# A change to a kernel

A Trainium2 kernel in raw Bass. Each change is traced through the code before it is run; then its result is given, and at the end why.

## The inputs

From the reference program:

~~~python
D_MODEL = 1024
BATCH = 1
SEQ = 512
DEPTH = 2
N_A = DEPTH // 2
N_B = DEPTH - N_A
HG_DK = 128
HG_HEADS = D_MODEL // HG_DK
HG_DV = D_MODEL // HG_HEADS
HG_WIDTH = HG_HEADS * HG_DK
HG_VWIDTH = HG_HEADS * HG_DV
HG_CHUNK = 64
ATT_HD = 64
ATT_QH = D_MODEL // ATT_HD
ATT_KVH = 4
ATT_G = ATT_QH // ATT_KVH
WINDOW = 128
FFN_HIDDEN = -(-8 * D_MODEL // (3 * 256)) * 256
PLE_DIM = 256
DEEPNORM_ALPHA = (2.0 * DEPTH) ** 0.25
DEEPNORM_BETA = (8.0 * DEPTH) ** -0.25
LN_EPS = 1e-5
RMS_EPS = 1e-6
kernel_name = 'yoco_hgrn2_swa_sink_alibi_deepnorm'
_drawn_inputs = setup_inputs
def setup_inputs(seed: int = 0) -> dict:
    key = jax.random.key(seed)
    ks = jax.random.split(key, 24)
    D = D_MODEL
    nrm = lambda k, shape, scale: jax.random.normal(k, shape, jnp.float32) * scale
    kvd = ATT_KVH * ATT_HD
    qd = ATT_QH * ATT_HD
    return {
        'x': nrm(ks[0], (BATCH, SEQ, D), 1.0),
        'p': nrm(ks[1], (DEPTH, BATCH, SEQ, PLE_DIM), 1.0),
        'a_w_in': jnp.concatenate([
            nrm(ks[2], (N_A, D, 2 * HG_WIDTH), D ** -0.5),
            nrm(ks[3], (N_A, D, HG_VWIDTH), D ** -0.5 * DEEPNORM_BETA),
            nrm(ks[4], (N_A, D, HG_VWIDTH), D ** -0.5)], axis=-1),
        'a_lower_bound': nrm(ks[5], (N_A + 1, HG_WIDTH), 0.5),
        'a_norm_gain': 1.0 + nrm(ks[6], (N_A, HG_DV), 0.05),
        'a_w_out': nrm(ks[7], (N_A, HG_VWIDTH, D), HG_VWIDTH ** -0.5 * DEEPNORM_BETA),
        'kv_w': jnp.concatenate([
            nrm(ks[8], (D, kvd), D ** -0.5),
            nrm(ks[9], (D, kvd), D ** -0.5 * DEEPNORM_BETA)], axis=-1),
        'kv_b': nrm(ks[10], (2 * kvd,), 0.02),
        'b_w_q': nrm(ks[11], (N_B, D, qd), D ** -0.5),
        'b_b_q': nrm(ks[12], (N_B, qd), 0.02),
        'b_sinks': nrm(ks[13], (N_B, ATT_QH), 1.0),
        'b_w_out': nrm(ks[14], (N_B, qd, D), qd ** -0.5 * DEEPNORM_BETA),
        'b_b_out': nrm(ks[15], (N_B, D), 0.02),
        'ffn_w_gate_up': nrm(ks[16], (DEPTH, D, 2 * FFN_HIDDEN), D ** -0.5),
        'ffn_w_down': nrm(ks[17], (DEPTH, FFN_HIDDEN, D), FFN_HIDDEN ** -0.5 * DEEPNORM_BETA),
        'ple_w_up': nrm(ks[18], (DEPTH, PLE_DIM, D), PLE_DIM ** -0.5 * DEEPNORM_BETA),
        'ple_w_gate': nrm(ks[19], (DEPTH, D, D), D ** -0.5),
        'ple_b_gate': nrm(ks[20], (DEPTH, D), 0.02),
        'ln_gain': 1.0 + nrm(ks[21], (DEPTH, 3, D), 0.05),
        'ln_bias': nrm(ks[22], (DEPTH, 3, D), 0.02),
    }
def setup_inputs(seed=0):
    import zlib
    import numpy as np
    out = dict(_drawn_inputs(seed))
    spreads = {}
    factors = {'a_lower_bound': 4.652,
     'a_norm_gain': 5.055,
     'kv_b': 8.0,
     'b_b_q': 64.0,
     'b_sinks': 7.24,
     'b_b_out': 4.05,
     'ple_b_gate': 27.74}
    for name, (base, spread) in spreads.items():
        noise = np.random.default_rng([zlib.crc32(name.encode()), seed]).standard_normal(out[name].shape)
        drawn = base * np.exp(spread * noise) if base else spread * noise
        out[name] = __import__('jax').numpy.asarray(drawn.astype(out[name].dtype))
    for name, factor in factors.items():
        out[name] = (out[name] * factor).astype(out[name].dtype)
    return out
~~~

## The kernel

This version passes the check below. Parts that the changes do not touch are left out, as marked.

~~~python
from contextlib import ExitStack
import concourse.bass as bass
from concourse import mybir
F32 = mybir.dt.float32
F32R = mybir.dt.float32r
BF16 = mybir.dt.bfloat16
U16 = mybir.dt.uint16
ALU = mybir.AluOpType
ACT = mybir.ActivationFunctionType
AX_X = mybir.AxisListType.X
P = 128
def yoco_trunk(nc, x_in, p_in, a_w_in, a_lb, a_gain, a_w_out, kv_w, kv_b, w_q, b_q, sinks, w_o, b_o,
               w_gu, w_dn, w_up, w_gate, b_gate, ln_g, ln_b, out):
    S, D = x_in.shape[1:]
    NT = D // P
    TT = S // P
    HEADS = NT
    KVD = kv_w.shape[1] // 2
    KVH, HD = 4, 64
    G = D // HD // KVH
    QH = KVH * G
    WIN = P
    F = w_dn.shape[1]
    PT = w_up.shape[1] // P
    LAYERS = w_gu.shape[0]
    ALPHA = (2.0 * LAYERS) ** 0.25
    QSCALE = float(P) ** -0.5
    ASCALE = float(HD) ** -0.5
    LEVELS = P.bit_length() - 1
    FT = F // P
    PARTS = [8, 8, FT - 16]
    KMAX = NT + PT
    HALF = S // 2
    FAR = 1e30
    assert S == 512 and TT == 4 and NT == 8 and PARTS[2] % 2 == 0
    SPLIT_AT = {1: 4, 3: 5, 5: 6, 7: 7, 9: 8, 11: 9, 12: 10, 13: 11}
    OUT_AT = {13: [(0, [0, 1, 2])], 14: [(0, [3, 4])], 15: [(1, [0, 1, 2, 3, 4])],
              16: [(0, [5]), (1, [5]), (2, [0, 1, 2])], 17: [(2, [3, 4, 5]), (3, [0, 1, 2])], 18: [(3, [3])],
              19: [(3, [4]), (0, [6]), (1, [6]), (0, [7]), (1, [7]), (3, [5]), (2, [6]), (3, [6]), (2, [7]), (3, [7])]}
    RESULT = [(2 * hf + t, side) for hf in range(2) for side in range(2) for t in range(2)]
    R_HG = 0
    R_WO = R_HG + HEADS
    at = R_WO + NT // 4
    R_GU, R_DN, R_PLE = [], [], []
    for layer in range(LAYERS):
        if layer == 1:
            R_KV = at
            R_Q = R_KV + 1
            R_AO = R_Q + 2
# ... lines 50 to 58 left out
    ROUNDS = at
    M_HG, M_GU, M_AT = 0, [[8, 16, 24], [38, 46, 54]], 30
    with ExitStack() as ctx:
        def sb(name, shape, dt=F32):
            return ctx.enter_context(nc.sbuf_tensor(name, shape, dt))
        def sem(name):
            return ctx.enter_context(nc.semaphore(name))
        bank = ctx.enter_context(nc.psum_tensor("bank", [P, 8, S], F32))
# ... lines 67 to 77 left out
        ident = sb("ident", [P, P])
        ones_d = sb("ones_d", [P, P])
        ones_v = sb("ones_v", [P, P])
        vec = sb("vec", [P, 160])
        lbs = sb("lbs", [P, 3, HEADS])
        sink = sb("sink", [P, QH])
        stat = sb("stat", [P, 2, 5, TT])
        arena = sb("arena", [P, 12288])
        taken = [0]
        def carve(words):
            taken[0] += words
            assert taken[0] <= 12288
            return arena[:, taken[0] - words:taken[0]]
        q_t, f_t, k_raw, k_dec, q_dec, g_t = (carve(S) for _ in range(6))
# ... lines 92 to 109 left out
        q_s = [carve(S) for _ in range(2)]
        v_cols = p_t[0].rearrange("p b h t -> p (b h t)").rearrange("p (u t) -> p u t", u=2)
        taken[0] = shared
        sq = [carve(S) for _ in range(2)]
        act_t = [carve(S) for _ in range(2)]
        hid = [carve(S) for _ in range(2)]
        sum_y, sum_sq, mean, mean_sq, var, rstd = (carve(S) for _ in range(6))
        out_rows = arena[:, 0:TT * D].rearrange("p (t d) -> p t d", t=TT)
        C_G, C_B = 0, LAYERS * 3 * NT
        C_KV = 2 * LAYERS * 3 * NT
        C_BQ = C_KV + 2 * KVD // P
        C_BO = C_BQ + NT
        N_A = C_BO + NT
        C_PG = N_A
        C_LB = C_PG + LAYERS * NT
        C_NG = C_LB + 2 * NT
        N_ALL = C_NG + 1
# ... lines 127 to 138 left out
        x_f32, x_hi_ready, x_ready = sem("x_f32"), sem("x_hi_ready"), sem("x_ready")
# ... lines 140 to 149 left out
            sem(n) for n in ("o_squared", "o_copied", "o_mean_sq", "o_rms_r", "o_inv_r", "o_normed", "o_gated", "o_hi"))
        silu_r = [sem(f"silu{i}") for i in range(LAYERS)]
        hhi_r = [sem(f"hidden_hi{i}") for i in range(LAYERS)]
        gate_r = sem("ple_gate")
        biased = sem("ao_biased")
        y_r, sq_done, sumy_r, sumsq_r = (sem(n) for n in ("y_ready", "y_squared", "sum_y_r", "sum_sq_r"))
        stat_mm, mean_r, msq_r, var_r, std_r, rstd_r = (
            sem(n) for n in ("stat_mm", "mean_r", "mean_sq_r", "var_r", "std_r", "rstd_r"))
        cen_r, nrm_r = sem("centred"), sem("normed")
        half_done = sem("half_done")
        q_ok = sem("query_tile")
        up_r = sem("ple_last_product")
        k_w, k_ok, v_w, v_turn, v_ok = (sem(n) for n in ("k_biased", "k_both", "v_biased", "v_turned_b", "v_ok"))
        s_done, sc_r, mx_r, nmx_r, exp_r, den_r, rden_r, p_r = (
            sem(n) for n in ("scores_done", "scores_r", "max_r", "neg_max_r", "exp_r", "den_r", "rden_r", "p_r"))
        t_done, pta_r, ptb_r, pv_done, ohi_r = (sem(n) for n in ("p_turned", "pt_a", "pt_b", "pv_done", "att_hi"))
        fin_t, fin_c, stored = sem("out_turned"), sem("out_copied"), sem("stored")
        block = ctx.enter_context(nc.Block())
        def freed(r):
            return r - (HEADS - 1)
        def x_before(n):
            return NT + 2 * NT * n
        def bank_of(hf, u):
            return u if hf == 0 else 2 + u
        def half(hf):
            return slice(hf * HALF, (hf + 1) * HALF)
        def f32(ap):
            return ap.bitcast(F32)
        def second(ap, l):
            return ap.rearrange("p (b two r) -> p b two r", two=2, r=1 << l)[:, :, 1, :]
        def first(ap, l):
            return ap.rearrange("p (b two r) -> p b two r", two=2, r=1 << l)[:, :, 0, :]
        def totals(l, which):
            t = tot[l].rearrange("p (b two) -> p b two", two=2)[:, :, which:which + 1]
            return t.to_broadcast([P, S >> (l + 1), 1 << l])
        @block.sync
        def _(sp):
            def load(r, par, u, src, kt):
                s = 2 * par + u
                if not (isinstance(r, int) and r == 0):
                    sp.wait_ge(w_lo_ready, 4 * r + s - 3)
                sp.dma_start(w_raw[:, s, 0:kt * P].rearrange("p (k n) -> p k n", k=kt), src
                             ).then_inc(w_landed[s], 16)
            def tile_of(w, n, k0, kt):
                return w[k0 * P:(k0 + kt) * P, bass.ds(n, P)].rearrange("(k p) n -> p k n", p=P)
            def square(r, w):
                for i in range(2):
                    for s in range(4):
                        load(r + i, s // 2, s % 2, tile_of(w, (4 * i + s) * P, 0, NT), NT)
            def head_units(h):
                for s in range(4):
                    load(h, s // 2, s % 2, tile_of(a_w_in[0], s * D + h * P, 0, NT), NT)
            def rows(side):
                at_ = slice(side * S, (side + 1) * S)
                sp.dma_start(x_rows[:, :, at_], x_in[:, :, at_].rearrange("b (t p) d -> p (b t) d", p=P)
                             ).then_inc(rows_landed[side], 16)
            rows(0)
            for s in range(4):
# ... lines 208 to 287 left out
            def centre(n):
                for hf in range(2):
                    pool.wait_ge(mean_r, 2 * n + hf + 1)
                    for k in range(NT):
                        pool.tensor_tensor(x[:, k, half(hf)], x[:, k, half(hf)], mean[:, half(hf)], ALU.subtract
                                           ).then_inc(cen_r, 1)
            def keep(n):
                for k in range(NT):
                    c = C_B + NT * n + k
                    pool.wait_ge(x_ready, x_before(n) + NT + k + 1)
                    pool.tensor_tensor(x[:, k, :], x[:, k, :], vec[:, c:c + 1].to_broadcast([P, S]), ALU.add
                                       ).then_inc(x_kept, 1)
            def split_lo(r, kt):
                for s in (2, 3):
                    pool.wait_ge(w_hi_ready, 4 * r + s + 1)
                    pool.wait_ge(w_lo_ready, 4 * r + s)
                    pool.tensor_tensor(w_lo[:, s, 0:kt * P], w_raw[:, s, 0:kt * P], f32(w_hi[:, s, 0:kt * P]),
                                       ALU.subtract).then_inc(w_lo_ready, 1)
# ... lines 306 to 330 left out
        def _(act):
            def split_unit_hi(r, s, kt):
                act.wait_ge(w_landed[s], 16 * (r + 1))
                act.activation(w_hi[:, s, 0:kt * P], w_raw[:, s, 0:kt * P], ACT.Copy).then_inc(w_hi_ready, 1)
            def split_hi(r, par, kt):
                for u in range(2):
                    s = 2 * par + u
                    act.wait_ge(w_landed[s], 16 * (r + 1))
                    if kt > NT:
                        layer = R_PLE.index(r if r in R_PLE else r - 1)
                        act.wait_ge(up_landed[s], 16 * (2 * layer + r - R_PLE[layer] + 1))
                    if not (isinstance(r, int) and r == 0):
                        act.wait_ge(unit_done, 4 * r + 2 * par - 2)
                    act.activation(w_hi[:, s, 0:kt * P], w_raw[:, s, 0:kt * P], ACT.Copy).then_inc(w_hi_ready, 1)
# ... lines 345 to 366 left out
            def embedding_hi(layer):
                for k in range(PT):
                    act.wait_ge(turned, 1 + NT + PT * layer + k + 1)
                    act.activation(pe_hi[:, k, :], bank[:, 4 + k, :], ACT.Copy).then_inc(p_hi_ready, 1)
            def project(i):
                act.wait_ge(unit_done, 4 * i + 2)
                act.activation(s_q, bank[:, 0, :], ACT.Sigmoid).then_inc(sq_r, 1)
                act.activation(s_f, bank[:, 1, :], ACT.Sigmoid).then_inc(sf_r, 1)
                act.activation(s_n, bank[:, 1, :], ACT.Sigmoid, scale=-1.0).then_inc(sn_r, 1)
            def project_vg(i):
                act.wait_ge(unit_done, 4 * i + 4)
                act.activation(v_t, bank[:, 2, :], ACT.Copy).then_inc(vt_r, 1)
                act.activation(s_g, bank[:, 3, :], ACT.Sigmoid).then_inc(sg_r, 1)
            def keys(h):
                act.wait_ge(pe_kt, h + 1)
                act.activation(kd_row[:, :, :], bank[:, 6, 0:3 * P].rearrange("p (c k) -> p c k", c=3), ACT.Copy
                               ).then_inc(kt_r, 1)
            def readout(h):
                act.wait_ge(pe_o, h + 1)
                act.activation(o_sq, bank[:, 6, :], ACT.Square).then_inc(osq_r, 1)
                act.activation(o_row, bank[:, 6, :], ACT.Copy).then_inc(orow_r, 1)
                act.wait_ge(pe_ms, h + 1)
                act.activation(o_rms, bank[:, 7, :], ACT.Sqrt, bias=eps_rms).then_inc(rms_r, 1)
            def mixed(h):
                act.wait_ge(og_r, h + 1)
                act.activation(mid_hi[:, bass.ds(h, 1), :].rearrange("p a s -> p (a s)"), o_g, ACT.Copy
                               ).then_inc(oh_r, 1)
# ... lines 394 to 420 left out
            def squares(n, i, par):
                for u in range(2):
                    j = 4 * i + 2 * par + u
                    act.wait_ge(y_r, 10 * n + j + 1)
                    if j >= 2:
                        act.wait_ge(sumsq_r, 7 * n + max(1, j - 2))
                    act.activation(sq[u], x[:, j, :], ACT.Square).then_inc(sq_done, 1)
            def norm(n, r, next_kt, take=None):
                def square(hf, u):
                    if take is not None:
                        take(hf, u)
                    at_ = half(hf)
                    act.wait_ge(y_r, 10 * n + 5 + 2 * hf + u)
                    if hf == 0:
                        act.wait_ge(sumsq_r, 7 * n + 2 + u)
                    act.activation(sq[u % 2][:, at_], x[:, NT // 2 + u, at_], ACT.Square).then_inc(sq_done, 1)
                def mean_squared(hf):
                    act.wait_ge(stat_mm, 2 * n + hf + 1)
                    act.activation(mean[:, half(hf)], bank[:, 6 + hf, 0:HALF], ACT.Copy).then_inc(mean_r, 1)
                    act.activation(mean_sq[:, half(hf)], bank[:, 6 + hf, 0:HALF], ACT.Square).then_inc(msq_r, 1)
                def deviation(hf):
                    act.wait_ge(var_r, 4 * n + 2 * hf + 2)
                    act.activation(rstd[:, half(hf)], var[:, half(hf)], ACT.Sqrt).then_inc(std_r, 1)
                def apply(hf, ks):
                    for k in ks:
                        at_, c = half(hf), C_B + NT * n + k
                        act.wait_ge(nrm_r, 2 * NT * n + NT * hf + k + 1)
                        if n < 3 * LAYERS - 1:
                            act.activation(x_hi[:, k, at_], x[:, k, at_], ACT.Identity, bias=vec[:, c:c + 1]
                                           ).then_inc(x_hi_ready, 1)
                        else:
                            act.activation(x[:, k, at_], x[:, k, at_], ACT.Identity, bias=vec[:, c:c + 1]
                                           ).then_inc(x_f32, 1)
                square(0, 2)
                square(0, 3)
                act.activation(vec[0:1, N_ALL + 1 + n:N_ALL + 2 + n], eps_rms[0:1, :], ACT.Sqrt)
                mean_squared(0)
                square(1, 2)
                deviation(0)
                square(1, 3)
                apply(0, range(3))
                mean_squared(1)
                apply(0, range(3, 5))
                deviation(1)
                apply(0, range(5, NT - 1))
                if next_kt is not None:
                    split_hi(r + 1, 1, next_kt)
                apply(0, [NT - 1])
                apply(1, range(NT))
            def rounds(r0, n, kt, next_kt, take):
                for i in range(n):
                    if i:
                        split_hi(r0 + i, 1, kt)
                    take(i, 0)
                    split_hi(r0 + i + 1, 0, kt if i < n - 1 else next_kt)
                    take(i, 1)
            def last_rounds(r, kt, next_kt, take):
                take(0, 0)
                split_hi(r + 1, 0, kt)
                take(0, 1)
                split_hi(r + 1, 1, kt)
                take(1, 0)
                if next_kt is not None:
                    split_hi(r + 2, 0, next_kt)
            def hidden(layer, part, i, par):
                r = R_GU[layer][part] + i
                n = sum(PARTS[:part]) + 2 * i + par
                act.wait_ge(unit_done, 4 * r + 2 * par + 2)
                act.activation(act_t[par], bank[:, 2 * par, :], ACT.Silu).then_inc(silu_r[layer], 1)
                act.wait_ge(bank_free[par], freed(r + 1))
                act.activation(mid_hi[:, bass.ds(2 * i + par, 1), :].rearrange("p a s -> p (a s)"), hid[par],
                               ACT.Copy).then_inc(hhi_r[layer], 1)
            def last_pair(to, hf, u, r, n, func, bias):
                if hf == 0:
                    act.wait_ge(half_done, 2 * n + u - 1)
                else:
                    act.wait_ge(unit_done, 4 * r + u + 1)
                return act.activation(to[:, half(hf)], bank[:, bank_of(hf, u), 0:HALF], func, bias=bias)
# ... lines 499 to 510 left out
            for layer in range(LAYERS):
                if layer == 1:
                    act.wait_ge(unit_done, 4 * R_KV + 2)
                    act.wait_ge(far_ready, 1)
                    for u in range(2):
                        for side in range(2):
                            at_ = slice(HD * side, HD * side + HD)
                            ins = act.activation(k_pad[at_, 2 * u + side, WIN:], bank[at_, u, :], ACT.Identity,
                                                 bias=vec[at_, C_KV + u:C_KV + u + 1])
                            ins.then_inc(bank_free[0] if u and side else k_w, 1)
                    split_hi(R_Q, 0, NT)
                    act.wait_ge(unit_done, 4 * R_KV + 4)
# ... lines 523 to 559 left out
                    def bias_out(i, par):
                        for u in range(2):
                            j = 4 * i + 2 * par + u
                            act.wait_ge(unit_done, 4 * R_AO + 4 * i + 2 * par + 2)
                            if i or par:
                                act.wait_ge(y_r, 10 * 3 + j - 1)
                            act.activation(act_t[u], bank[:, 2 * par + u if j else 7, :], ACT.Identity,
                                           bias=vec[:, C_BO + j:C_BO + j + 1]).then_inc(biased, 1)
                    def bias_last(hf, u):
                        if hf == 0:
                            act.wait_ge(y_r, 10 * 3 + 3 + u)
                        c = C_BO + NT // 2 + u
                        last_pair(act_t[u % 2], hf, u, R_AO + 1, 3, ACT.Identity, vec[:, c:c + 1]
                                  ).then_inc(biased, 1)
# ... lines 574 to 586 left out
                    def gate_up(i, next_kt):
                        hidden(layer, part, i, 0)
                        split_hi(r + i + 1, 0, next_kt)
                        hidden(layer, part, i, 1)
                        split_hi(r + i + 1, 1, next_kt)
# ... lines 592 to 601 left out
                def embed(i, par):
                    gate(layer, i, par)
                    squares(3 * layer + 2, i, par)
                def gate_last(hf, u):
                    if hf == 0:
                        act.wait_ge(bank_free[0], freed(R_PLE[layer] + 2))
                    c = C_PG + NT * layer + NT // 2 + u
                    last_pair(act_t[u % 2], hf, u, R_PLE[layer] + 1, 3 * layer + 2, ACT.Sigmoid, vec[:, c:c + 1]
                              ).then_inc(gate_r, 1)
# ... lines 611 to 614 left out
        def _(dve):
            def split_unit_lo(r, s, kt):
                dve.wait_ge(w_hi_ready, 4 * r + s + 1)
                dve.tensor_tensor(w_lo[:, s, 0:kt * P], w_raw[:, s, 0:kt * P], f32(w_hi[:, s, 0:kt * P]),
                                  ALU.subtract).then_inc(w_lo_ready, 1)
            def split_lo(r, par, kt):
                for u in range(2):
                    split_unit_lo(r, 2 * par + u, kt)
# ... lines 623 to 637 left out
            def embedding_lo(layer):
                for k in range(PT):
                    dve.wait_ge(p_hi_ready, PT * layer + k + 1)
                    dve.tensor_tensor(pe_lo[:, k, :], bank[:, 4 + k, :], f32(pe_hi[:, k, :]), ALU.subtract
                                      ).then_inc(p_lo_ready, 1)
            dve.memset(a_mat, 0.0).then_inc(a_r, 1)
            def project(i):
                dve.wait_ge(sq_r, i + 1)
                dve.scalar_tensor_tensor(q_t, bank[:, 0, :], QSCALE, s_q, ALU.mult, ALU.mult).then_inc(q_r, 1)
                dve.wait_ge(sf_r, i + 1)
                dve.tensor_scalar(f_t, s_f, lbs[:, 1, bass.ds(i, 1)], lbs[:, 0, bass.ds(i, 1)], ALU.mult, ALU.add
                                  ).then_inc(f_r, 1)
                dve.wait_ge(sn_r, i + 1)
                dve.tensor_scalar(k_raw, s_n, lbs[:, 1, bass.ds(i, 1)], None, ALU.mult).then_inc(k_r, 1)
            def gate_of(i):
                dve.wait_ge(sg_r, i + 1)
                dve.tensor_tensor(g_t, bank[:, 3, :], s_g, ALU.mult).then_inc(g_r, 1)
            def query(i):
                dve.wait_ge(q_r, i + 1)
                dve.wait_ge(f_r, i + 1)
                dve.tensor_tensor(q_dec, q_t, f_t, ALU.mult).then_inc(qd_r, 1)
# ... lines 659 to 679 left out
            def states(h):
                dve.wait_ge(pe_ds, h + 1)
                dve.wait_ge(tot_r, LEVELS * h + LEVELS)
                term = bank[:, 7, 0:3 * P].rearrange("p (c v) -> p c v", c=3)
                dve.tensor_copy(state[:, 0, :], term[:, 0, :]).then_inc(st_r, 1)
                for c in (1, 2):
                    dve.wait_ge(st_r, 3 * h + c)
                    dve.scalar_tensor_tensor(state[:, c, :], state[:, c - 1, :], tot[LEVELS][:, c:c + 1],
                                             term[:, c, :], ALU.mult, ALU.add).then_inc(st_r, 1)
            def gated(h):
                dve.wait_ge(orow_r, h + 1)
                dve.wait_ge(g_r, h + 1)
                dve.scalar_tensor_tensor(o_n, o_row, vec[:, C_NG:C_NG + 1], g_t, ALU.mult, ALU.mult
                                         ).then_inc(on_r, 1)
# ... lines 694 to 716 left out
            def head(i):
                split_lo(i, 1, NT)
                scores_of(i - 1, not (isinstance(i, int) and i == 1))
                split_lo(i + 1, 0, NT)
                project(i)
                states(i - 1)
                dve.wait_ge(pe_o, i)
                query(i)
                gated(i - 1)
# ... lines 726 to 738 left out
            def sums(n, i, par):
                pp = 2 * i + par
                dve.wait_ge(y_r, 10 * n + 2 * pp + 2)
                if pp == 0:
                    dve.tensor_tensor(sum_y, x[:, 0, :], x[:, 1, :], ALU.add).then_inc(sumy_r, 1)
                    dve.wait_ge(sq_done, 10 * n + 2)
                    dve.tensor_tensor(sum_sq, sq[0], sq[1], ALU.add).then_inc(sumsq_r, 1)
                else:
                    for j in (2 * pp, 2 * pp + 1):
                        dve.wait_ge(sumy_r, 7 * n + j - 1)
                        dve.tensor_tensor(sum_y, sum_y, x[:, j, :], ALU.add).then_inc(sumy_r, 1)
                    for j in (2 * pp, 2 * pp + 1):
                        dve.wait_ge(sq_done, 10 * n + j + 1)
                        dve.wait_ge(sumsq_r, 7 * n + j - 1)
                        dve.tensor_tensor(sum_sq, sum_sq, sq[j % 2], ALU.add).then_inc(sumsq_r, 1)
            def sums_half(n, hf):
                at_ = half(hf)
                dve.wait_ge(y_r, 10 * n + 7 + 2 * hf)
                dve.wait_ge(sumy_r, 7 * n + 5 + hf)
                dve.tensor_tensor(sum_y[:, at_], sum_y[:, at_], x[:, NT - 2, at_], ALU.add).then_inc(sumy_r, 1)
                dve.wait_ge(sq_done, 10 * n + 7 + 2 * hf)
                dve.wait_ge(sumsq_r, 7 * n + 5 + hf)
                dve.tensor_tensor(sum_sq[:, at_], sum_sq[:, at_], sq[0][:, at_], ALU.add).then_inc(sumsq_r, 1)
            def free_bank(par):
                dve.engine_nop().then_inc(bank_free[par], 1)
            def norm(n, r, next_kt, take):
                def variance(hf):
                    at_ = half(hf)
                    dve.wait_ge(msq_r, 2 * n + hf + 1)
                    dve.tensor_tensor(var[:, at_], bank[:, 6 + hf, HALF:S], mean_sq[:, at_], ALU.subtract
                                      ).then_inc(var_r, 1)
                    dve.wait_ge(var_r, 4 * n + 2 * hf + 1)
                    dve.tensor_scalar(var[:, at_], var[:, at_], 0.0, 1e-5, ALU.max, ALU.add).then_inc(var_r, 1)
                def invert(hf):
                    dve.wait_ge(std_r, 2 * n + hf + 1)
                    dve.reciprocal(rstd[:, half(hf)], rstd[:, half(hf)]).then_inc(rstd_r, 1)
                    dve.wait_ge(rstd_r, 2 * n + hf + 1)
                def low(hf, k):
                    if n < 3 * LAYERS - 1:
                        c = C_B + NT * n + k
                        dve.wait_ge(x_hi_ready, x_before(n) + NT * hf + k + 1)
                        dve.scalar_tensor_tensor(x_lo[:, k, half(hf)], x[:, k, half(hf)], vec[:, c:c + 1],
                                                 f32(x_hi[:, k, half(hf)]), ALU.add, ALU.subtract
                                                 ).then_inc(x_ready, 1)
                def scale(hf, k):
                    c = C_G + NT * n + k
                    dve.wait_ge(cen_r, 2 * NT * n + NT * hf + k + 1)
                    dve.scalar_tensor_tensor(x[:, k, half(hf)], x[:, k, half(hf)], vec[:, c:c + 1],
                                             rstd[:, half(hf)], ALU.mult, ALU.mult).then_inc(nrm_r, 1)
                take(0, 2)
                sums_half(n, 0)
                take(0, 3)
                take(1, 2)
                variance(0)
                sums_half(n, 1)
                invert(0)
                scale(0, 0)
                take(1, 3)
                free_bank(1)
                for k in range(1, NT):
                    scale(0, k)
                    low(0, k - 1)
                    if k == 4:
                        variance(1)
                    if k == 6:
                        invert(1)
                scale(1, 0)
                low(0, NT - 1)
                for k in range(1, NT):
                    scale(1, k)
                    low(1, k - 1)
                low(1, NT - 1)
                if next_kt is not None:
                    dve.wait_ge(w_lo_ready, 4 * r + 8)
            def rounds(r0, n, kt, next_kt, take):
                for i in range(n):
                    if i:
                        split_lo(r0 + i, 1, kt)
                    take(i, 0)
                    split_lo(r0 + i + 1, 0, kt if i < n - 1 else next_kt)
                    take(i, 1)
            def last_rounds(r, kt, next_kt, take):
                take(0, 0)
                split_lo(r + 1, 0, kt)
                take(0, 1)
                split_lo(r + 1, 1, kt)
                take(1, 0)
                if next_kt is not None:
                    split_lo(r + 2, 0, next_kt)
            def add_to_stream(n, r0, scale, final, kept=None):
                def take(i, par):
                    r = r0 + i
                    for u in range(2):
                        j = 4 * i + 2 * par + u
                        dve.wait_ge(unit_done, 4 * r + 2 * par + u + 1)
                        if kept is not None:
                            dve.wait_ge(x_kept, kept + j + 1)
                        ins = dve.scalar_tensor_tensor(x[:, j, :], x[:, j, :], scale, bank[:, 2 * par + u, :],
                                                       ALU.mult, ALU.add)
                        if final:
                            ins.then_inc(y_r, 1)
                    if not final:
                        ins.then_inc(bank_free[par], 1)
                    else:
                        sums(n, i, par)
                        free_bank(par)
                return take
            def add_half(n, r, scale):
                def take(hf, u):
                    if hf == 0:
                        dve.wait_ge(half_done, 2 * n + u - 1)
                    else:
                        dve.wait_ge(unit_done, 4 * r + u + 1)
                    at_ = x[:, NT // 2 + u, half(hf)]
                    dve.scalar_tensor_tensor(at_, at_, scale, bank[:, bank_of(hf, u), 0:HALF],
                                             ALU.mult, ALU.add).then_inc(y_r, 1)
                return take
            def hidden(layer, part, i, par):
# ... lines 857 to 868 left out
            for layer in range(LAYERS):
                if layer == 1:
# ... lines 871 to 879 left out
                    def query_tile(j):
                        dve.wait_ge(unit_done, 4 * R_Q + j + 1)
                        dve.tensor_scalar(q_s[j % 2], bank[:, 7, :], vec[:, C_BQ + j:C_BQ + j + 1], ASCALE,
                                          ALU.add, ALU.mult).then_inc(q_ok, 1)
                        if j % 2:
                            free_bank(j // 2 % 2)
# ... lines 886 to 929 left out
                    def project_out(i, par):
                        for u in range(2):
                            j = 4 * i + 2 * par + u
                            dve.wait_ge(biased, j + 1)
                            dve.wait_ge(x_kept, NT * 2 + j + 1)
                            dve.scalar_tensor_tensor(x[:, j, :], x[:, j, :], ALPHA, act_t[u], ALU.mult, ALU.add
                                                     ).then_inc(y_r, 1)
                        free_bank(par)
                        sums(3, i, par)
                    def project_last(hf, u):
                        dve.wait_ge(biased, 5 + 2 * hf + u)
                        dve.wait_ge(x_kept, NT * 2 + NT // 2 + u + 1)
                        at_ = x[:, NT // 2 + u, half(hf)]
                        dve.scalar_tensor_tensor(at_, at_, ALPHA, act_t[u % 2][:, half(hf)], ALU.mult, ALU.add
                                                 ).then_inc(y_r, 1)
                    split_lo(R_AO + 1, 0, NT)
                    project_out(0, 0)
# ... lines 947 to 954 left out
                    def gate_up(i, next_kt):
                        hidden(layer, part, i, 0)
                        split_lo(r + i + 1, 0, next_kt)
                        hidden(layer, part, i, 1)
                        split_lo(r + i + 1, 1, next_kt)
# ... lines 960 to 971 left out
                def embed(i, par):
# ... lines 973 to 977 left out
                    for u in range(2):
                        j = 4 * i + 2 * par + u
                        dve.wait_ge(x_kept, NT * (3 * layer + 1) + j + 1)
                        dve.scalar_tensor_tensor(x[:, j, :], x[:, j, :], ALPHA, hid[u], ALU.mult, ALU.add
                                                 ).then_inc(y_r, 1)
                    sums(3 * layer + 2, i, par)
                def embed_last(hf, u):
                    at_ = half(hf)
                    dve.wait_ge(gate_r, 10 * layer + 5 + 2 * hf + u)
                    dve.tensor_tensor(hid[u % 2][:, at_], bank[:, bank_of(hf, u), HALF:S], act_t[u % 2][:, at_],
                                      ALU.mult).then_inc(up_r, 1)
                    dve.wait_ge(up_r, 4 * layer + 2 * hf + u - 1)
                    dve.wait_ge(x_kept, NT * (3 * layer + 1) + NT // 2 + u + 1)
                    y = x[:, NT // 2 + u, at_]
                    dve.scalar_tensor_tensor(y, y, ALPHA, hid[u % 2][:, at_], ALU.mult, ALU.add).then_inc(y_r, 1)
                next_kt = NT if layer == 0 else None
                last_rounds(R_PLE[layer], KMAX, next_kt, embed)
                norm(3 * layer + 2, R_PLE[layer] + 1, next_kt, embed_last)
            for n, (t, side) in enumerate(RESULT):
                dve.wait_ge(fin_t, n // 2 + 1)
                dve.tensor_copy(out_rows[:, t, side * S:(side + 1) * S], bank[:, 2 * t + side, :]
                                ).then_inc(fin_c, 1)
        @block.tensor
        def _(pe):
            def product(to, s, k, hi, lo, start, stop):
                cols = slice(k * P, (k + 1) * P)
                pe.matmul(to, w_hi[:, s, cols], hi, start=start, stop=False)
                pe.matmul(to, w_hi[:, s, cols], lo, start=False, stop=False)
                return pe.matmul(to, w_lo[:, s, cols], hi, start=False, stop=stop)
            def free(r, par, taken=None):
                if isinstance(taken, tuple):
                    pe.wait_ge(*taken)
                elif taken is not None:
                    pe.wait_ge(taken, r)
                elif not isinstance(r, int) or r > 0:
                    pe.wait_ge(bank_free[par], freed(r))
# ... lines 1014 to 1026 left out
                    if also is not None:
                        also(k)
            def opening(r, n, up=None):
                free(r, 0)
                for hf in range(2):
                    for k in range(NT):
                        pe.wait_ge(x_ready, x_before(n) + NT * hf + k + 1)
                        for s in range(2):
                            if k == 0 and hf == 0:
                                pe.wait_ge(w_lo_ready, 4 * r + s + 1)
                            ins = product(bank[:, s, half(hf)], s, k, x_hi[:, k, half(hf)], x_lo[:, k, half(hf)],
                                          k == 0, k == NT - 1)
                            if up is None and hf and k == NT - 1:
                                ins.then_inc(unit_done, 1)
            def up_product(to, s, cols):
                for k in range(PT):
                    ins = product(to, s, NT + k, pe_hi[:, k, cols], pe_lo[:, k, cols], k == 0, k == PT - 1)
                return ins
            def statistics(n, hf):
                at_, to = half(hf), bank[:, 6 + hf, :]
                pe.wait_ge(sumy_r, 7 * n + 6 + hf)
                pe.matmul(to[:, 0:HALF], ones_d[:, :], sum_y[:, at_], start=True, stop=False)
                pe.wait_ge(y_r, 10 * n + 8 + 2 * hf)
                pe.matmul(to[:, 0:HALF], ones_d[:, :], x[:, NT - 1, at_], start=False, stop=True)
                pe.wait_ge(sumsq_r, 7 * n + 6 + hf)
                pe.matmul(to[:, HALF:S], ones_d[:, :], sum_sq[:, at_], start=True, stop=False)
                pe.wait_ge(sq_done, 10 * n + 8 + 2 * hf)
                pe.matmul(to[:, HALF:S], ones_d[:, :], sq[1][:, at_], start=False, stop=True
                          ).then_inc(stat_mm, 1)
            def closing(r, kt, hi, lo, n, up=False):
                free(r, 1)
                for hf in range(2):
                    if hf:
                        pe.wait_ge(bank_free[0], freed(r + 1))
                    for u in (2, 3):
                        pe.wait_ge(w_lo_ready, 4 * r + u + 1)
                        to = bank[:, bank_of(hf, u), :]
                        for k in range(kt):
                            ins = product(to[:, 0:HALF], u, k, hi[:, k, half(hf)], lo[:, k, half(hf)],
                                          k == 0, k == kt - 1)
                            if hf and u == 2 and k == 4:
                                statistics(n, 0)
                        if up:
                            ins = up_product(to[:, HALF:S], u, half(hf))
                        ins.then_inc(unit_done if hf else half_done, 1)
                statistics(n, 1)
            def turn_stream(ks):
                for k in ks:
                    if k >= 4:
                        pe.wait_ge(x_hi_ready, k - 3)
                    for t in range(TT):
                        ins = pe.transpose(bank[:, 4 + k % 4, t * P:(t + 1) * P],
                                           x_rows[:, t, k * P:(k + 1) * P], ident[:, :])
                    ins.then_inc(turned, 1)
# ... lines 1081 to 1089 left out
            pe.transpose(bank[:, 4, P:P + N_ALL - N_A], vec_rows[0:N_ALL - N_A, 1, :],
                         ident[0:N_ALL - N_A, 0:N_ALL - N_A]).then_inc(turned, 1)
            def turn_embedding(layer):
                pe.wait_ge(p_landed[layer], 16)
                for k in range(PT):
                    for t in range(TT):
                        ins = pe.transpose(bank[:, 4 + k, t * P:(t + 1) * P], p_rows[:, t, k * P:(k + 1) * P],
                                           ident[:, :])
                    ins.then_inc(turned, 1)
# ... lines 1099 to 1170 left out
            def rounds(r0, n, kt, hi, lo, ready, base):
                if n:
                    with pe.Fori(r0, r0 + n) as r:
                        pair(r, 0, kt, hi, lo, ready, base)
                        pair(r, 1, kt, hi, lo, ready, base)
            pair(R_WO + 1, 0, NT, mid_hi, mid_lo, None, 0)
            closing(R_WO + 1, NT, mid_hi, mid_lo, 0)
            for layer in range(LAYERS):
# ... lines 1179 to 1287 left out
                for pp in range(NT // 2 - 1):
# ... lines 1289 to 1297 left out
                                    pe.wait_ge(w_lo_ready, 4 * r + s + 1)
                                product(bank[:, s, :], s, k, x_hi[:, k, :], x_lo[:, k, :], k == 0, k == NT - 1)
                        pe.wait_ge(bank_free[1 - par], freed(r + par))
                    for u in range(2):
                        up_product(bank[:, 4 + u, :], 2 * par + u, slice(0, S)).then_inc(unit_done, 1)
                closing(R_PLE[layer] + 1, NT, x_hi, x_lo, n, up=True)
            for hf in range(2):
                for k in range(NT):
                    pe.wait_ge(x_f32, NT + NT * hf + k + 1)
                    for t in (2 * hf, 2 * hf + 1):
                        ins = pe.transpose(bank[:, 2 * t + k // 4, (k % 4) * P:(k % 4 + 1) * P],
                                           x[:, k, t * P:(t + 1) * P], ident[:, :])
                    if k % 4 == 3:
                        ins.then_inc(fin_t, 1)
_INS = ['x', 'p', 'a_w_in', 'a_lower_bound', 'a_norm_gain', 'a_w_out', 'kv_w', 'kv_b', 'b_w_q', 'b_b_q', 'b_sinks',
        'b_w_out', 'b_b_out', 'ffn_w_gate_up', 'ffn_w_down', 'ple_w_up', 'ple_w_gate', 'ple_b_gate', 'ln_gain',
        'ln_bias']
def kernel(**inputs):
    import numpy as _np
    import concourse.bacc as _bacc
# ... lines 1318 to 1321 left out
    for name in _INS:
        a = _np.ascontiguousarray(inputs[name])
        arrays[f"in_{name}_dram"] = a
        args.append(nc.dram_tensor(f"in_{name}_dram", a.shape, _mybir.dt.from_np(a.dtype), kind="ExternalInput").ap())
    shape = inputs['x'].shape
    args.append(nc.dram_tensor("out_0_dram", shape, _mybir.dt.float32, kind="ExternalOutput").ap())
# ... lines 1328 to 1331 left out
~~~

## The check

Each version is built for the chip and then run in the instruction-level simulator with its race detector on. The run must end, and the outputs must be finite and agree with the reference within bounds. A version can fail by a data race, a semaphore race, a deadlock, NaN or inf, wrong values, a read of memory that it has not written, or a refusal by the build. The simulator fills memory that was never written with NaN and refuses most reads of bytes that still belong to an earlier tile.

## Change 1, to the kernel above

~~~diff
--- before.py
+++ after.py
@@ -82,6 +82,7 @@
         lbs = sb("lbs", [P, 3, HEADS])
         sink = sb("sink", [P, QH])
         stat = sb("stat", [P, 2, 5, TT])
+        token = sb("token", [P, 2, 3, 2])
         arena = sb("arena", [P, 12288])
         taken = [0]
         def carve(words):
@@ -113,7 +114,7 @@
         sq = [carve(S) for _ in range(2)]
         act_t = [carve(S) for _ in range(2)]
         hid = [carve(S) for _ in range(2)]
-        sum_y, sum_sq, mean, mean_sq, var, rstd = (carve(S) for _ in range(6))
+        sum_y, sum_sq, mean, diag = (carve(S) for _ in range(4))
         out_rows = arena[:, 0:TT * D].rearrange("p (t d) -> p t d", t=TT)
         C_G, C_B = 0, LAYERS * 3 * NT
         C_KV = 2 * LAYERS * 3 * NT
@@ -153,8 +154,8 @@
         gate_r = sem("ple_gate")
         biased = sem("ao_biased")
         y_r, sq_done, sumy_r, sumsq_r = (sem(n) for n in ("y_ready", "y_squared", "sum_y_r", "sum_sq_r"))
-        stat_mm, mean_r, msq_r, var_r, std_r, rstd_r = (
-            sem(n) for n in ("stat_mm", "mean_r", "mean_sq_r", "var_r", "std_r", "rstd_r"))
+        moments_mm, mean_mm, mean_r, var_r, std_r, inv_r, diag_r, spread_mm = (
+            sem(n) for n in ("moments_mm", "mean_mm", "mean_r", "var_r", "std_r", "inv_r", "diag_r", "spread_mm"))
         cen_r, nrm_r = sem("centred"), sem("normed")
         half_done = sem("half_done")
         q_ok = sem("query_tile")
@@ -434,13 +435,12 @@
                     if hf == 0:
                         act.wait_ge(sumsq_r, 7 * n + 2 + u)
                     act.activation(sq[u % 2][:, at_], x[:, NT // 2 + u, at_], ACT.Square).then_inc(sq_done, 1)
-                def mean_squared(hf):
-                    act.wait_ge(stat_mm, 2 * n + hf + 1)
+                def root(hf):
+                    act.wait_ge(var_r, 8 * n + 4 * hf + 4)
+                    act.activation(token[:, hf, 1, :], token[:, hf, 0, :], ACT.Sqrt).then_inc(std_r, 1)
+                def copy_mean(hf):
+                    act.wait_ge(mean_mm, 2 * n + hf + 1)
                     act.activation(mean[:, half(hf)], bank[:, 6 + hf, 0:HALF], ACT.Copy).then_inc(mean_r, 1)
-                    act.activation(mean_sq[:, half(hf)], bank[:, 6 + hf, 0:HALF], ACT.Square).then_inc(msq_r, 1)
-                def deviation(hf):
-                    act.wait_ge(var_r, 4 * n + 2 * hf + 2)
-                    act.activation(rstd[:, half(hf)], var[:, half(hf)], ACT.Sqrt).then_inc(std_r, 1)
                 def apply(hf, ks):
                     for k in ks:
                         at_, c = half(hf), C_B + NT * n + k
@@ -454,18 +454,17 @@
                 square(0, 2)
                 square(0, 3)
                 act.activation(vec[0:1, N_ALL + 1 + n:N_ALL + 2 + n], eps_rms[0:1, :], ACT.Sqrt)
-                mean_squared(0)
+                root(0)
+                copy_mean(0)
                 square(1, 2)
-                deviation(0)
                 square(1, 3)
-                apply(0, range(3))
-                mean_squared(1)
-                apply(0, range(3, 5))
-                deviation(1)
-                apply(0, range(5, NT - 1))
+                apply(0, [0])
+                root(1)
+                copy_mean(1)
+                apply(0, range(1, NT - 2))
                 if next_kt is not None:
                     split_hi(r + 1, 1, next_kt)
-                apply(0, [NT - 1])
+                apply(0, range(NT - 2, NT))
                 apply(1, range(NT))
             def rounds(r0, n, kt, next_kt, take):
                 for i in range(n):
@@ -763,16 +762,24 @@
                 dve.engine_nop().then_inc(bank_free[par], 1)
             def norm(n, r, next_kt, take):
                 def variance(hf):
-                    at_ = half(hf)
-                    dve.wait_ge(msq_r, 2 * n + hf + 1)
-                    dve.tensor_tensor(var[:, at_], bank[:, 6 + hf, HALF:S], mean_sq[:, at_], ALU.subtract
-                                      ).then_inc(var_r, 1)
-                    dve.wait_ge(var_r, 4 * n + 2 * hf + 1)
-                    dve.tensor_scalar(var[:, at_], var[:, at_], 0.0, 1e-5, ALU.max, ALU.add).then_inc(var_r, 1)
-                def invert(hf):
+                    moments, var, counted = bank[:, 2 + hf, 0:4], token[:, hf, 0, :], 8 * n + 4 * hf
+                    dve.wait_ge(moments_mm, 2 * n + hf + 1)
+                    dve.tensor_copy(var, moments[:, 0:2]).then_inc(var_r, 1)
+                    dve.wait_ge(var_r, counted + 1)
+                    dve.tensor_tensor(var, var, moments[:, 0:2], ALU.mult).then_inc(var_r, 1)
+                    dve.wait_ge(var_r, counted + 2)
+                    dve.tensor_tensor(var, moments[:, 2:4], var, ALU.subtract).then_inc(var_r, 1)
+                    dve.wait_ge(var_r, counted + 3)
+                    dve.tensor_scalar(var, var, 0.0, 1e-5, ALU.max, ALU.add).then_inc(var_r, 1)
+                def diagonal(hf):
                     dve.wait_ge(std_r, 2 * n + hf + 1)
-                    dve.reciprocal(rstd[:, half(hf)], rstd[:, half(hf)]).then_inc(rstd_r, 1)
-                    dve.wait_ge(rstd_r, 2 * n + hf + 1)
+                    dve.reciprocal(token[:, hf, 2, :], token[:, hf, 1, :]).then_inc(inv_r, 1)
+                    dve.wait_ge(inv_r, 2 * n + hf + 1)
+                    for c in range(2):
+                        at_ = slice((2 * hf + c) * P, (2 * hf + c + 1) * P)
+                        ins = dve.tensor_scalar(diag[:, at_], ident[:, :], token[:, hf, 2, c:c + 1], float(P),
+                                                ALU.mult, ALU.mult)
+                    ins.then_inc(diag_r, 1)
                 def low(hf, k):
                     if n < 3 * LAYERS - 1:
                         c = C_B + NT * n + k
@@ -782,26 +789,27 @@
                                                  ).then_inc(x_ready, 1)
                 def scale(hf, k):
                     c = C_G + NT * n + k
+                    dve.wait_ge(spread_mm, 2 * n + hf + 1)
                     dve.wait_ge(cen_r, 2 * NT * n + NT * hf + k + 1)
                     dve.scalar_tensor_tensor(x[:, k, half(hf)], x[:, k, half(hf)], vec[:, c:c + 1],
-                                             rstd[:, half(hf)], ALU.mult, ALU.mult).then_inc(nrm_r, 1)
+                                             bank[:, 6 + hf, HALF:S], ALU.mult, ALU.mult).then_inc(nrm_r, 1)
                 take(0, 2)
                 sums_half(n, 0)
                 take(0, 3)
+                variance(0)
+                diagonal(0)
                 take(1, 2)
-                variance(0)
                 sums_half(n, 1)
-                invert(0)
                 scale(0, 0)
                 take(1, 3)
                 free_bank(1)
                 for k in range(1, NT):
                     scale(0, k)
                     low(0, k - 1)
-                    if k == 4:
+                    if k == 1:
                         variance(1)
-                    if k == 6:
-                        invert(1)
+                    if k == 3:
+                        diagonal(1)
                 scale(1, 0)
                 low(0, NT - 1)
                 for k in range(1, NT):
@@ -1030,6 +1038,8 @@
                 free(r, 0)
                 for hf in range(2):
                     for k in range(NT):
+                        if hf == 0 and k == 5:
+                            spread(n, 1)
                         pe.wait_ge(x_ready, x_before(n) + NT * hf + k + 1)
                         for s in range(2):
                             if k == 0 and hf == 0:
@@ -1043,16 +1053,22 @@
                     ins = product(to, s, NT + k, pe_hi[:, k, cols], pe_lo[:, k, cols], k == 0, k == PT - 1)
                 return ins
             def statistics(n, hf):
-                at_, to = half(hf), bank[:, 6 + hf, :]
-                pe.wait_ge(sumy_r, 7 * n + 6 + hf)
-                pe.matmul(to[:, 0:HALF], ones_d[:, :], sum_y[:, at_], start=True, stop=False)
-                pe.wait_ge(y_r, 10 * n + 8 + 2 * hf)
-                pe.matmul(to[:, 0:HALF], ones_d[:, :], x[:, NT - 1, at_], start=False, stop=True)
-                pe.wait_ge(sumsq_r, 7 * n + 6 + hf)
-                pe.matmul(to[:, HALF:S], ones_d[:, :], sum_sq[:, at_], start=True, stop=False)
-                pe.wait_ge(sq_done, 10 * n + 8 + 2 * hf)
-                pe.matmul(to[:, HALF:S], ones_d[:, :], sq[1][:, at_], start=False, stop=True
-                          ).then_inc(stat_mm, 1)
+                at_, moments, to = half(hf), bank[:, 2 + hf, :], bank[:, 6 + hf, 0:HALF]
+                for m, (total, last_tile) in enumerate(((sum_y, x[:, NT - 1, :]), (sum_sq, sq[1]))):
+                    pe.wait_ge((sumy_r, sumsq_r)[m], 7 * n + 6 + hf)
+                    pe.wait_ge((y_r, sq_done)[m], 10 * n + 8 + 2 * hf)
+                    for c in range(2):
+                        chunk, col = slice((2 * hf + c) * P, (2 * hf + c + 1) * P), slice(2 * m + c, 2 * m + c + 1)
+                        pe.matmul(moments[:, col], total[:, chunk], ones_d[:, 0:1], start=True, stop=False)
+                        ins = pe.matmul(moments[:, col], last_tile[:, chunk], ones_d[:, 0:1], start=False, stop=True)
+                ins.then_inc(moments_mm, 1)
+                pe.matmul(to, ones_d[:, :], sum_y[:, at_], start=True, stop=False)
+                pe.matmul(to, ones_d[:, :], x[:, NT - 1, at_], start=False, stop=True).then_inc(mean_mm, 1)
+            def spread(n, hf):
+                pe.wait_ge(mean_r, 2 * n + hf + 1)
+                pe.wait_ge(diag_r, 2 * n + hf + 1)
+                pe.matmul(bank[:, 6 + hf, HALF:S], ones_v[:, :], diag[:, half(hf)], start=True, stop=True
+                          ).then_inc(spread_mm, 1)
             def closing(r, kt, hi, lo, n, up=False):
                 free(r, 1)
                 for hf in range(2):
@@ -1066,6 +1082,8 @@
                                           k == 0, k == kt - 1)
                             if hf and u == 2 and k == 4:
                                 statistics(n, 0)
+                            if hf and u == 3 and k == 3:
+                                spread(n, 0)
                         if up:
                             ins = up_product(to[:, HALF:S], u, half(hf))
                         ins.then_inc(unit_done if hf else half_done, 1)
@@ -1301,6 +1319,7 @@
                     for u in range(2):
                         up_product(bank[:, 4 + u, :], 2 * par + u, slice(0, S)).then_inc(unit_done, 1)
                 closing(R_PLE[layer] + 1, NT, x_hi, x_lo, n, up=True)
+            spread(3 * LAYERS - 1, 1)
             for hf in range(2):
                 for k in range(NT):
                     pe.wait_ge(x_f32, NT + NT * hf + k + 1)
~~~

### Trace

1. Hunks in diff order.
- `token` [P,2,3,2] added: 48 bytes per partition.
- The arena tail becomes `sum_y, sum_sq, mean, diag`; `mean_sq, var, rstd` go.
- `stat_mm, msq_r, rstd_r` go; `moments_mm, mean_mm, inv_r, diag_r, spread_mm` come.
- ACT: `root` and `copy_mean` replace `mean_squared` and `deviation`; the `apply` order moves.
- DVE: `variance` works on [P,2] from banks 2+hf; `diagonal` builds `diag`; `scale` reads `bank[:, 6 + hf, HALF:S]`.
- PE: `statistics` is split; `spread` is called in `closing`, in `opening` at k == 5, and once before the final transposes.

2. Operands. `pe.matmul(moments[:, col], total[:, chunk], ones_d[:, 0:1], ...)` has K=128, M=128, N=1, so partition t receives token t's sum. Columns 0,1 are means and 2,3 are mean squares, as `variance` slices them. Each column's group closes before the next `start=True`; the Trainium skill says that flag clears bits across the bank, not data, so earlier columns survive. DVE takes at most one PSUM input in each of its new instructions. `spread` gives the sum over partitions of `ones_v` times `diag`. With `ones_v` at 1/128 (its fill is left out; it serves the 128-wide head mean), the factor `float(P)` cancels exactly.

3. Is bank 2 free when the half-0 moments are written? PE is in `closing` with hf=1, u=2, k=4, accumulating in bank 4. `pe.wait_ge(y_r, 10n+8)` precedes the first moment matmul. Six full tiles give 10n+6, so 8 means that `take(0,2)` and `take(0,3)` have read banks 2 and 3. Bank 3 for half 1 is free by the same count, which that wait closes.

4. Can bank 3 be overwritten before `variance(1)`, since `free_bank(1)` now precedes that read? On PE the next bank 2/3 products come after `opening`, whose `spread(n, 1)` waits `diag_r` at 2n+2. `diagonal(1)` follows `variance(1)` on DVE. For the last norm, `spread(3 * LAYERS - 1, 1)` stands before the transposes. Bank 3 is covered where `opening` follows each norm; those calls are partly left out.

5. Counts. `var_r` takes four increments per half, eight per norm: n=0 waits 4 and 8, n=2 waits 20 and 24, n=5 waits 44 and 48. `std_r`, `inv_r`, `diag_r`, `mean_r`, `spread_mm` rise one per half, and their waits use 2n+hf+1. Each has one incrementing engine.

6. Is there a cycle? Half 0: PE issues moments, DVE `variance(0)`, ACT `root(0)`, DVE `diagonal(0)`, then `take(1,2)`. PE already gave `unit_done` for u=2 before stopping at u=3, k=3 in `spread(n,0)`, and `copy_mean(0)` precedes `square(1,2)`. Half 1: PE `opening` needs x_ready for k=0..4, then `diag_r`. DVE runs `diagonal(1)` at k==3, needing `root(1)`, which follows `apply(0,[0])`; `scale(1,0)` comes after `low(0,6)`. `low(0,4)` is issued at k=5 and needs no spread of half 1. No cycle appears.

7. SBUF reuse. `sq[1]` and `sum_sq` are released through `moments_mm` to DVE and on to ACT by `var_r`. `x` is rewritten by `centre` only after `mean_r`, which follows `mean_mm`, the last PE read. `diag` is rewritten by DVE after `scale` waited `spread_mm`. `token` slots are chained by `var_r`, `std_r` and `inv_r`, and the reads of its last slot by `diag_r` to PE and `spread_mm` back to DVE. Which other arena tenants lie over `diag` is in left-out lines.

8. Bank 6 and 7 reads by `scale` are a new lifetime: until `scale(hf, 7)` ends, PE must not touch bank 6+hf. In an ordinary norm, `opening` finishes only after the x_ready count of `low(1,7)`, which DVE issues after `scale(1,7)`. Within it PE writes bank 7 by `spread(n,1)` while DVE reads bank 6: separate banks.

9. The last norm, n=5, has no `opening`. After `spread(5,1)` PE goes to the final loop: `pe.wait_ge(x_f32, NT + NT * hf + k + 1)` then transposes into `bank[:, 2 * t + k // 4, (k % 4) * P:...]`. For hf=0, t is 0 and 1: banks 0 to 3. For hf=1, t is 2 and 3: banks 4 and 6 for k=0..3, banks 5 and 7 for k=4..7.
Bank 6 at hf=1, k=0: x_f32 = 17 means `apply(1,0)`, which waited nrm_r for `scale(1,0)`, issued after every `scale(0,k)`. Ordered.

10. Bank 7 at hf=1, k=4: the wait is x_f32 ≥ 8+8+5 = 21. That is `apply(1,4)`, which waited nrm_r ≥ 80+8+5 = 93, that is `scale(1,4)`. Does anything order the transpose after `scale(1,5)`, `(1,6)`, `(1,7)`? These read `bank[:, 7, 256:512]`. The only intermediaries are ACT's applies one tile at a time and Pool's `cen_r`, neither of which waits for later scales. `spread_mm` and `diag_r` order only the earlier side. So PE writes bank 7 columns 0:128 while DVE may read columns 256:512 of that bank.

11. The overlap also reaches bytes. At k=6 the transpose with t=3 writes columns 256:384 of bank 7, after x_f32 ≥ 23, which implies only `scale(1,6)`. `scale(1,7)` reads columns 256:512, the inverse deviations of half 1, with no edge to it. The old code read SBUF `rstd` there, and bank 7's other readers had finished before `scale(1,0)`, so the loop needed no further wait. The Trainium skill's PSUM page states that a TensorE write and a VectorE read of one bank and quadrant at the same time collide, even at disjoint columns.

12. Weighing. The steady norms hold together, given the unseen openings. The exit is not covered: the transposes for k=4..6 in half 1 reach bank 7 with no order against the remaining `scale(1,k)` reads. The missing edge exists on every schedule. Wrong values would follow only if k=6 actually overtakes `scale(1,7)`, so the race is ranked first. The expected failure is a PSUM data race between PE's final transposes and DVE's last scales.

Verdict before the run: it fails with a data race (chance of passing: 6 in 100).

### Result

The version failed with a data race.

~~~text
PsumBankConflict: PSUM bank conflict (core 0): PE WRITE(bank) and the earlier DVE READ(bank) both use PSUM bank 7, partitions 0-31, and nothing orders them: the earlier instruction is DVE instruction #1208 and engine PE is only synchronized with DVE instructions through #1207.
Prior Instruction I-5011 : DVE TensorScalarPtr wait:S[centred]>=94 out=[dt.float32@x_set+2816:[[4096, 128], [1, 256]]] in=[dt.float32@x_set+2816:[[4096, 128], [1, 256]], dt.float32@vec_set+45:[[160, 128], [1, 1]], dt.float32@bank_set+3840:[[4096, 128], [1, 256]]] op0=AluOpType.mult reverse0=False op1=AluOpType.mult reverse1=False apply_transpose=False is_tensor_scalar_addr=False is_scalar_tensor_tensor=True is_tensor_tensor_scan=False negate_second_output=False  update:S[normed]++1
Current Instruction I-9958 :  PE Matmult out=[dt.float32@bank_set+3584:[[4096, 128], [1, 128]]] in=[dt.float32@ident_set:[[128, 128], [1, 128]], dt.float32@x_set+2432:[[4096, 128], [1, 128]]] start_tensor_calc=True stop_tensor_calc=True is_transpose=True tile_size=(128, 128) tile_position=(0, 0) 
~~~

## Trying a fix

Steps 10 and 11 found it. I-5011 waits `S[centred]>=94`, so it is `scale(1,5)`; its operand `bank_set+3840` is bank 7, column 256. I-9958 is the k=4, t=3 transpose to `bank_set+3584`, bank 7, column 0. The repair must order it after `scale(1,7)`: `normed` at 96.

~~~diff
--- before.py
+++ after.py
@@ -1324,4 +1324,6 @@
                 for k in range(NT):
                     pe.wait_ge(x_f32, NT + NT * hf + k + 1)
+                    if hf and k == NT // 2:
+                        pe.wait_ge(nrm_r, 2 * NT * 3 * LAYERS)
                     for t in (2 * hf, 2 * hf + 1):
                         ins = pe.transpose(bank[:, 2 * t + k // 4, (k % 4) * P:(k % 4 + 1) * P],
~~~

Each norm adds 16 to `nrm_r`, so six norms end at 96, which `scale(1,7)` of the last norm supplies. PE then writes bank 7 after every read of its spread. `scale(1,7)` needs only Pool's centring and `spread(5,1)`, both earlier than the wait, so no cycle forms. The bank 6 transposes already follow all of `scale(0,k)`. What remains is a value error or an exit fault that the first stop hid. Chance of passing: 93 in 100.

The patched version passed the check.

The pass confirms the edge and shows no later fault in the simulator; the patched version was not run on a chip. It cures the race and gives up the overlap of the k=4 to 6 transposes of half 1 with the last scales; the k=7 ones already followed `scale(1,7)` through `x_f32`. The t=2 transposes for k=4 to 6 go into bank 5 and wait too, without need.

In the try, "both earlier than the wait" holds for `spread(5,1)` alone: the centring runs on Pool, and its last tiles may still be in progress when PE waits. It does not wait for these transposes, so the conclusion stands.

## Why change 1 failed

The rule is in the Trainium skill's PSUM page: a TensorE write and a VectorE read of one bank and quadrant at once collide, even at disjoint columns.

Before the change `scale` took `rstd` from SBUF, and bank 7's readers had finished before `scale(1, 0)`, so `x_f32` was enough.

A chip is exposed: where the two overlap in time, status 1004 and mostly wrong reads are to be expected by that page (not run).

The trace in hindsight. The forecast was right. Step 10 decided it: it found that the wait on `x_f32` gives no edge to the later scales.

Step 12 is false at "Wrong values would follow only if k=6 actually overtakes": the PSUM page says colliding readers mostly get wrong data even at disjoint columns, so the transposes at k=4 and k=5 can also spoil reads on a chip.

Step 2 guessed the fill of `ones_v`, step 4 relied on `opening` calls partly left out, and step 7 left arena overlap open. The patched version keeps those lines, which settles them for the simulator only.

To carry over. When an operand moves from SBUF into a PSUM bank, find the next access of that bank by any other engine, the exit code included, and check that its wait covers the last read, not only the read of the tile it consumes.
